# A change to a kernel

A Trainium2 kernel in raw Bass. Each change is traced through the code before it is run; then its result is given, and at the end why.

## The inputs

From the reference program:

~~~python
D_MODEL = 1024
BATCH = 1
SEQ = 1024
DEPTH = 2
MIX_WIDTH = D_MODEL
RWKV_WIDTH = MIX_WIDTH // 2
RWKV_HEAD = 64
RWKV_HEADS = RWKV_WIDTH // RWKV_HEAD
W_LORA = 64
A_LORA = 64
G_LORA = 128
LRU_WIDTH = MIX_WIDTH - RWKV_WIDTH
LRU_BLOCKS = 8
LRU_BLOCK = LRU_WIDTH // LRU_BLOCKS
LRU_CONV = 4
LRU_C = 8.0
S5_WIDTH = MIX_WIDTH
S5_GROUP = 16
S5_GROUPS = S5_WIDTH // S5_GROUP
S5_STATE = 64
D_FF = 2816
FFN_CONV = 3
NORM_EPS = 1e-6
GN_EPS = 64e-5
N_EVEN = (DEPTH + 1) // 2
N_ODD = DEPTH // 2
RWKV_SHIFT_COLS = 3 * RWKV_WIDTH + W_LORA + A_LORA + G_LORA
EVEN_IN_COLS = RWKV_SHIFT_COLS + 2 * LRU_WIDTH
kernel_name = "hybrid_rwkv7_rglru_s5_convffn"
~~~

The reference program's inputs, by name, type and shape:

~~~text
x: float32 [1, 1024, 1024]
e_norm_g: float32 [1, 1024]
e_w_in: float32 [1, 1024, 2816]
e_mu: float32 [1, 1792]
e_w0: float32 [1, 512]
e_w2: float32 [1, 64, 512]
e_a0: float32 [1, 512]
e_a2: float32 [1, 64, 512]
e_g2: float32 [1, 128, 512]
e_k_k: float32 [1, 512]
e_k_a: float32 [1, 512]
e_r_k: float32 [1, 8, 64]
e_ln_w: float32 [1, 512]
e_ln_b: float32 [1, 512]
e_conv_w: float32 [1, 4, 512]
e_conv_b: float32 [1, 512]
e_gate_a_w: float32 [1, 8, 64, 64]
e_gate_a_b: float32 [1, 512]
e_gate_x_w: float32 [1, 8, 64, 64]
e_gate_x_b: float32 [1, 512]
e_lru_lambda: float32 [1, 512]
e_w_out: float32 [1, 1024, 1024]
o_norm_g: float32 [1, 1024]
o_w_in: float32 [1, 1024, 1024]
o_A_re: float32 [1, 64, 64]
o_A_im: float32 [1, 64, 64]
o_log_dt: float32 [1, 64]
o_B_re: float32 [1, 64, 64, 16]
o_B_im: float32 [1, 64, 64, 16]
o_C_re: float32 [1, 64, 16, 64]
o_C_im: float32 [1, 64, 16, 64]
o_D: float32 [1, 1024]
o_w_glu: float32 [1, 1024, 2048]
f_norm_g: float32 [2, 1024]
f_w_up: float32 [2, 1024, 5632]
f_conv_w: float32 [2, 3, 5632]
f_conv_b: float32 [2, 5632]
f_w_down: float32 [2, 2816, 1024]
final_norm_g: float32 [1024]
~~~

## The kernel

This version passes the check below. Parts that the changes do not touch are left out, as marked.

~~~python
import math
from contextlib import ExitStack
import concourse.bass as bass
from concourse import mybir
F32 = mybir.dt.float32
F32R = mybir.dt.float32r
ALU = mybir.AluOpType
ACT = mybir.ActivationFunctionType
P = 128
D_MODEL = 1024
SEQ = 1024
HALF = 512
DT = D_MODEL // P
RW = 512
RT = RW // P
# ... lines 16 to 24 left out
CH = 128
# ... lines 26 to 45 left out
def trunk(nc, io, out):
# ... lines 47 to 63 left out
        def wait(self):
            self.eng.wait_ge(self.sem, self.loop + self.n)
# ... lines 66 to 83 left out
        def wait(self, eng, name, i, k=1, back=0):
            eng.wait_ge(sem(f"{self.tag}_{name}"), i * self.per[name] + ((2 - back) * self.per[name] + k))
        def up(self, ins, name):
            ins.then_inc(sem(f"{self.tag}_{name}"), 1)
# ... lines 88 to 108 left out
    class Dense:
# ... lines 110 to 125 left out
        def take_hi(self, act, kt, pair, par, first=0, end=None, held=0):
            pair, par = ((pair + (first + par) // 2), (first + par) % 2) if first else (pair, par)
            for k, n in self.chunks(kt)[first:end]:
                act.wait_ge(w_loaded[par], pair * 16 + 16)
                act.wait_ge(w_used, pair * 2 + (par + 1) - held)
                nc.scalar.copy(self.hi[:, par, 0:n, :], self.raw[:, par, 0:n, :]).then_inc(w_hi_done, 1)
                pair, par = (pair + 1, 0) if par else (pair, 1)
        def take_lo(self, pool, kt, pair, par, first=0, end=None):
# ... lines 134 to 152 left out
                        final = k + j == kt - 1 and w is self.lo
                        for h in range(2):
                            last = nc.tensor.matmul(acc[:, h * HALF:(h + 1) * HALF], w[:, par, j, :],
                                                    x[:, k + j, h * HALF:(h + 1) * HALF], start=first, stop=final)
                last.then_inc(w_used, 1)
                pair, par = (pair + 1, 0) if par else (pair, 1)
    def dense_credit_pool(pool):
        pool.sem_inc(w_lo_done, 2)
    def dense_credit_pe(pe):
        pe.sem_inc(w_used, 2)
    def dense_credit_dve(dve):
        dve.sem_inc(unit_free, 2)
    proj = ctx.enter_context(ExitStack())
    EV = 22
    CONV0, GATE0 = 14, 18
    LRU_TILES = EV - CONV0
    p_even = sb(proj, "p_even", [P, EV, SEQ])
    P_EVEN_AT = nc.sbuf_base - 4 * EV * SEQ
    LEVELS = 7
    level_mask = sb(proj, "level_mask", [P, LEVELS, P])
    causal = sb(proj, "causal", [P, 2, P])
    TOP_AT = P_EVEN_AT + 4 * 43968
    unscale = nc.alloc_sbuf_tensor_at("unscale", [P, 1], F32, offset=TOP_AT - 32)
    head_ones = nc.alloc_sbuf_tensor_at("head_ones", [P, P], F32, offset=TOP_AT)
    centre = nc.alloc_sbuf_tensor_at("centre", [P, P], F32, offset=TOP_AT + 4 * P)
    mid = nc.alloc_sbuf_tensor_at("mid", [P, RT], F32, offset=TOP_AT - 64)
    mid_scale = nc.alloc_sbuf_tensor_at("mid_scale", [P, 2, RT], F32, offset=TOP_AT - 96)
    end_scale = nc.alloc_sbuf_tensor_at("end_scale", [P, 2, RT], F32, offset=TOP_AT - 128)
    ones, lora_x, sig_g = (nc.alloc_sbuf_tensor_at(n, [P, CH], F32, offset=TOP_AT - 128 - 4 * CH * (k + 1))
                           for k, n in enumerate(("r_ones", "lora_x", "sig_g")))
    w_in = io["e_w_in"].rearrange("a (k p) n -> (a p) k n", p=P)
    names = ("decay", "logsum", "grow", "a", "kk", "ksq", "k2", "rk")
    flat_temps = p_even[:, 18:22, :].rearrange("p c t -> p (c t)")
    T = {n: flat_temps[:, HALF * k:HALF * (k + 1)].rearrange("p (i t) -> p i t", i=RT)
         for k, n in enumerate(names)}
    y_sq = T["ksq"]
    y_last, norm_last = T["grow"], T["a"]
    B_TOK, K_TOK, V_TOK = 0, 1, 2
# ... lines 191 to 205 stand in the diff
    def per_channel(name):
        return prm[:, COL[name]:COL[name] + RT].unsqueeze(2).to_broadcast([P, RT, CH])
    def over_tokens(ap, n=CH):
        return ap.unsqueeze(2).to_broadcast([P, RT, n])
    def tokens(first, n, c):
        return p_even[:, first:first + n, bass.ds(c * CH, CH)]
    def tt(out_, a, b, op):
        return nc.vector.tensor_tensor(out_, a, b, op)
    def psum4(ap):
        return ap.rearrange("p (i t) -> p i t", i=RT)
    def product4(bank, lhs, rhs, begin=True, end=True):
        for i in range(RT):
            last = nc.tensor.matmul(bank[:, i * CH:(i + 1) * CH], lhs(i), rhs(i), start=begin, stop=end,
                                    skip_group_check=not (begin and end))
        return last
    def lora_codes_pe(pe, c):
        pe.wait_ge(lora_loaded, 96 if c else 48)
        wait(pe, "lora_in", c, 2)
        wait(pe, "turned_kept", c, 3, back=1)
        for i in range(RT):
            for k in range(2):
                rows = slice(k * HEAD, (k + 1) * HEAD)
                last = nc.tensor.matmul(prep_ps[k][:, i * CH:(i + 1) * CH], lora_w[rows, i * P:(i + 1) * P],
                                        lora_x[rows, :], start=True, stop=True)
                if i == RT - 1:
                    up(last, "lora")
    def lora_gate_pe(pe, c):
        wait(pe, "lora_in", c, 3)
        wait(pe, "biased", c, 1)
        up(product4(prep_ps[0], lambda i: lora_g[:, i * P:(i + 1) * P], lambda i: sig_g[:, :]), "lora")
    def head_sums(bank, sq):
        return nc.tensor.matmul(bank[:, :], head_ones[:, :], sq, start=True, stop=True)
    def k_sum_pe(pe, c):
        wait(pe, "ksq", c)
        wait(pe, "biased", c, 2)
        up(head_sums(prep_ps[1], T["ksq"]), "k_sum")
    def bonus_pe(pe, c):
        wait(pe, "rk", c, 2)
        wait(pe, "g_kept", c)
        up(nc.tensor.matmul(prep_ps[0][:, :], head_ones[:, :], T["rk"], start=True, stop=True), "bonus_sum")
    def centre_pe(pe, c):
        wait(pe, "y", c)
        if isinstance(c, int) and c == last_chunk - 1:
            wait(pe, "turned_kept", c + 1, 2)
# ... lines 250 to 255 left out
    def turn_pe(pe, c, s, n):
        src = (b_t[:, s, :, :], k_t[:, s, :, :], v_now[:, :, :])[n]
        if n == B_TOK:
            if c:
                wait(pe, "bonus", c)
            wait(pe, "bk", c, 3 if c else 2)
        if n == K_TOK:
            wait(pe, "kk", c)
            wait(pe, "bk", c, 1 if c else 3)
        if n == V_TOK:
            wait(pe, "turned_kept", c, 1)
            wait(pe, "v_now", c)
        bank = prep_ps[n % 2]
        for i in range(RT):
            last = nc.tensor.transpose(bank[:, i * CH:(i + 1) * CH], src[:, i, :], ident[:, :])
        up(last, "turned")
    def scores_pe(pe, c, s, n):
        src = b_t if n < 2 else k_t
        if n == 0:
            wait(pe, "zr", c, 2)
            wait(pe, "bk", c, 3 if c else 2)
        if n == 1:
            wait(pe, "sa", c, 2, back=1)
        if n == 2:
            wait(pe, "state", c, 1, back=1)
            wait(pe, "y", c, back=1)
        if n == 3:
            wait(pe, "a_kept", c, 4)
            wait(pe, "first", c, 4)
        for j in range(2):
            i = 2 * (n % 2) + j
            for g in range(2):
                rows = slice(g * HEAD, (g + 1) * HEAD)
                last = nc.tensor.matmul(score_banks[n][g][:, j * 2 * CH:(j + 1) * 2 * CH], src[rows, s, i, :],
                                        zr[rows, s, i, :, :], start=True, stop=True)
                if j == 1:
                    up(last, "a_ps")
    def beside_zeros(bank, i, lhs, tile, **flags):
        rhs = rounded[:, tile:EYE + 2:EYE + 1 - tile, :] if i == 0 else rounded[:, 0:tile + 1:tile, :]
        at = max(i - 1, 0) * CH
        return nc.tensor.matmul(bank[:, at:at + 2 * CH], lhs, rhs, skip_group_check=True, **flags)
    def units(bank, lhs, rhs, **flags):
        return nc.tensor.matmul(bank, lhs, rhs, skip_group_check=True, **flags)
    X_AT, XT_AT, MX_AT = ([1 + (2 * k + g) * RT for g in range(2)] for k in range(3))
# ... lines 300 to 306 stand in the diff
                last = beside_zeros(banks[g][1], i, mx[g][:, i, :], EYE, start=g == 1 and i == 0, stop=i == RT - 1)
            up(last, f"x_ps{g}")
    def grow_pe(pe, c, k):
        for g in range(2):
# ... lines 311 to 317 stand in the diff
    def add4(bank, lhs, rhs_at):
        for i in range(RT):
            last = beside_zeros(bank, i, lhs[:, i, :], rhs_at + i, start=i == 0, stop=i == RT - 1)
        return last
    def close_pe(pe, c, k):
        for g in range(2):
# ... lines 324 to 330 stand in the diff
            up(add4(banks[g][2], mx[g], XT_AT[g]), f"x_ps{g}")
    def refine_pe(pe, c, s):
        for g in range(2):
            wait(pe, f"x{g}", c, LEVELS)
            wait(pe, "a_less", c, g + 1)
            for i in range(RT):
                last = units(banks[g][0][:, i * CH:(i + 1) * CH], a_b[g][:, i, 0, :],
                             x_inv[g][:, i, :].bitcast(F32), start=i == 0, stop=i == RT - 1)
# ... lines 339 to 344 stand in the diff
                cols = slice((2 * i + g) * HEAD, (2 * i + g + 1) * HEAD)
                nc.tensor.matmul(akv_banks[g][:, i * HEAD:(i + 1) * HEAD], a_k[g][:, i, 0, :], vt[:, cols],
                                 start=i == 0, stop=False, skip_group_check=True)
        for i in range(RT):
            for g in range(2):
                rows = slice(g * HEAD, (g + 1) * HEAD)
                last = nc.tensor.matmul(akv_banks[g][:, i * HEAD:(i + 1) * HEAD], zr[rows, s, i, 0, :],
                                        state_mid[rows, i, :], start=False, stop=i == RT - 1, skip_group_check=True)
        up(last, "akv_ps")
        for g in range(2):
            wait(pe, f"res{g}", c)
            wait(pe, f"xt{g}", c, LEVELS - 1)
            up(add4(banks[g][2], mx[g], XT_AT[g]), f"res_ps{g}")
    def sa_pe(pe, c):
        wait(pe, "akv", c, 2)
        for g in range(2):
            wait(pe, f"x_t{g}", c)
            for i in range(RT):
                h = 2 * i + g
                last = nc.tensor.matmul(sa_banks[g][:, i * HEAD:(i + 1) * HEAD], x_t[g][:, i, :],
                                        akv[:, h * HEAD:(h + 1) * HEAD], start=True, stop=True)
            up(last, "sa_ps")
    def head_place(bank, width, i, g):
        return bank[g * HEAD:(g + 1) * HEAD, i * width:(i + 1) * width]
    def by_heads(op):
        for i in range(RT):
            for g in range(2):
                last = op(i, g, slice((2 * i + g) * HEAD, (2 * i + g + 1) * HEAD), slice(g * HEAD, (g + 1) * HEAD))
        return last
    def y_before_pe(pe, c, s):
        by_heads(lambda i, g, cols, rows: nc.tensor.matmul(
            head_place(y_bank, CH, i, g), state_mid[rows, i, :], zr[rows, s, i, 1, :], start=i == 0, stop=False,
            skip_group_check=True))
        by_heads(lambda i, g, cols, rows: nc.tensor.matmul(
            head_place(y_bank, CH, i, g), by_token[:, V_TOK, cols], a_k[g][:, i, 1, :], start=False, stop=False,
            skip_group_check=True))
    def state_before_pe(pe, c):
        by_heads(lambda i, g, cols, rows: nc.tensor.matmul(
            head_place(state_bank, HEAD, i, g), by_token[:, K_TOK, cols], by_token[:, V_TOK, cols], start=i == 0,
            stop=False, skip_group_check=True))
    def tail_pe(pe, c):
# ... lines 386 to 389 left out
        up(by_heads(lambda i, g, cols, rows: nc.tensor.matmul(
            head_place(y_bank, CH, i, g), sa[:, cols], a_b[g][:, i, 1, :], start=False, stop=i == RT - 1,
            skip_group_check=True)), "y_ps")
    def codes_act(act, c):
        wait(act, "lora", c, 3, back=1)
        up(nc.scalar.activation(lora_x[0:HEAD, :], p_even[0:HEAD, 12, bass.ds(c * CH, CH)], ACT.Tanh), "lora_in")
        up(nc.scalar.activation(lora_x[HEAD:P, :], p_even[HEAD:P, 12, bass.ds(c * CH, CH)], ACT.Copy), "lora_in")
        up(nc.scalar.activation(sig_g[:, :], p_even[:, 13, bass.ds(c * CH, CH)], ACT.Sigmoid), "lora_in")
    def sigmoids_act(act, c):
        wait(act, "biased", c, 1)
        up(nc.scalar.activation(T["decay"], T["decay"], ACT.Sigmoid), "sigmoid")
        wait(act, "biased", c, 2)
        up(nc.scalar.activation(T["a"], T["a"], ACT.Sigmoid), "sigmoid")
    def square_act(act, c):
        wait(act, "kk_raw", c)
        if c:
            wait(act, "bonus", c, back=1)
            wait(act, "y_sum", c, back=3)
        up(nc.scalar.activation(T["ksq"], T["kk"], ACT.Square), "ksq")
    def gate_act(act, c):
        wait(act, "k2", c, 2)
        wait(act, "lora", c, 3)
        up(nc.scalar.activation(tokens(4, RT, c), psum4(prep_ps[0]), ACT.Copy), "g_kept")
    def exps_act(act, c, s, k):
        if k == 0:
            wait(act, "centred", c, 1)
            wait(act, "state_mid", c, back=2)
            up(nc.scalar.activation(mid_scale[:, s, :], mid[:, :], ACT.Exp, scale=-EXP_MINUS_HALF), "exps")
            up(nc.scalar.activation(T["grow"], T["logsum"], ACT.Exp, scale=EXP_MINUS_HALF), "exps")
        else:
            wait(act, "centred", c, 2)
            up(nc.scalar.activation(T["decay"], T["decay"], ACT.Exp, scale=-EXP_MINUS_HALF), "exps")
            up(nc.scalar.activation(T["logsum"], T["logsum"], ACT.Exp, scale=-EXP_MINUS_HALF), "exps")
    def logs_act(act, c, first=0, n=2):
        tile_ = norms[:, first:first + n, :, :]
        if first == 0:
            wait(act, "k_floor", c)
        if first + n == 2:
            wait(act, "y_floor", c, back=2)
        up(nc.scalar.activation(tile_, tile_, ACT.Ln, scale=SUM_SCALE), "roots")
    def roots_act(act, c, first=0, n=2):
        tile_ = norms[:, first:first + n, :, :]
        wait(act, "roots", c, 1)
        up(nc.scalar.activation(tile_, tile_, ACT.Exp, scale=-0.5, bias=unscale[:, 0:1]), "roots")
    def centred_act(act, c, last=False):
        wait(act, "yc_ps", c)
        if not last:
            wait(act, "k_sum", c + 1)
        wait(act, "out", c, 4, back=1)
        up(nc.scalar.activation(y_c[:, :, :], psum4(prep_ps[1]), ACT.Copy), "y_sq")
        up(nc.scalar.activation(y_sq[:, :, :], psum4(prep_ps[1]), ACT.Square), "y_sq")
    def turn_act(act, c, n):
# ... lines 442 to 447 stand in the diff
        if k:
            wait(act, "x_ps0", c, 2 * k + 1)
            up(nc.scalar.copy(x_inv_t[0][:, :, :], psum4(banks[0][2])), "xt0")
    def tail_act(act, c):
        wait(act, "akv_ps", c)
        for g in range(2):
            up(nc.scalar.copy(by_half[:, g, :, :], akv_banks[g].rearrange("p (i v) -> p i v", i=RT)), "akv")
    def sa_act(act, c):
        for g in range(2):
            wait(act, "sa_ps", c, g + 1)
            up(nc.scalar.copy(by_half[:, g, :, :], sa_banks[g].rearrange("p (i v) -> p i v", i=RT)), "sa")
    def y_act(act, c):
        wait(act, "y_ps", c)
        wait(act, "out", c, 4, back=1)
        if c == last_chunk:
            wait(act, "bk", c, 3)
        up(nc.scalar.copy(y_last if c == last_chunk else y_c[:, :, :], psum4(m[1][:, HALF:SEQ])), "y")
    def biased_dve(dve, c):
        wait(dve, "lora", c, 2)
        wait(dve, "zr", c, 1, back=1)
        up(tt(T["decay"], psum4(prep_ps[0]), per_channel("e_w0"), ALU.add), "biased")
        wait(dve, "bk", c, 2, back=1)
        up(tt(T["a"], psum4(prep_ps[1]), per_channel("e_a0"), ALU.add), "biased")
    def logsum_dve(dve, c):
        wait(dve, "sigmoid", c, 1)
        for i in range(RT):
            up(nc.vector.tensor_tensor_scan(T["logsum"][:, i, :], ones[:, :], T["decay"][:, i, :], 0.0,
                                            ALU.mult, ALU.add), "logsum")
        wait(dve, "logsum", c, RT)
        wait(dve, "exps", c, 1, back=1)
        up(nc.vector.tensor_copy(mid[:, :], T["logsum"][:, :, CH // 2 - 1]), "mids")
    def k2_dve(dve, c):
        wait(dve, "sigmoid", c, 2)
        wait(dve, "bk", c, 3, back=1)
        up(nc.vector.scalar_tensor_tensor(out=T["k2"], in0=T["a"], scalar=-1.0, in1=per_channel("e_k_a"),
                                          op0=ALU.add, op1=ALU.mult), "k2")
        wait(dve, "k2", c, 1)
        up(nc.vector.scalar_tensor_tensor(out=T["k2"], in0=T["k2"], scalar=1.0, in1=tokens(4, RT, c),
                                          op0=ALU.add, op1=ALU.mult), "k2")
    def floor_dve(dve, c):
        wait(dve, "k_sum", c)
        wait(dve, "kk", c, back=1)
        up(nc.vector.tensor_scalar(norms[:, 0, :, :], psum4(prep_ps[1]), 1e-24, None, ALU.max), "k_floor")
    def y_floor_dve(dve, c):
        wait(dve, "y_sum", c)
        wait(dve, "gn", c, back=1)
        up(nc.vector.tensor_scalar(norms[:, 1, :, :], psum4(prep_ps[1]), 1.0 / HEAD, GN_EPS,
                                   ALU.mult, ALU.add), "y_floor")
    def zr_dve(dve, c, s):
        wait(dve, "roots", c, 2)
        up(tt(T["kk"], T["kk"], norms[:, 0, :, :], ALU.mult), "kk")
        wait(dve, "kk", c)
        wait(dve, "exps", c, 4)
        wait(dve, "y_ps", c, back=2)
        up(nc.vector.scalar_tensor_tensor(out=zr[:, s, :, 0, :], in0=T["kk"], scalar=-1.0, in1=T["decay"],
                                          op0=ALU.mult, op1=ALU.mult), "zr")
    def r_dve(dve, c, s):
        wait(dve, "exps", c, 4)
        wait(dve, "y_ps", c, back=2)
        up(tt(zr[:, s, :, 1, :], tokens(0, RT, c), T["logsum"], ALU.mult), "zr")
    def ends_dve(dve, c, s):
        up(nc.vector.tensor_copy(end_scale[:, s, :], T["logsum"][:, :, CH - 1]), "ends")
    def bonus_dve(dve, c):
        wait(dve, "bonus_sum", c)
        wait(dve, "v_now", c)
        up(tt(tokens(8, RT, c), psum4(prep_ps[0]), v_now[:, :, :], ALU.mult), "bonus")
    def gn_dve(dve, c):
        wait(dve, "roots", c + 2, 2)
# ... lines 516 to 536 stand in the diff
            if k == 1:
                wait(dve, "first_t", c, g + 1)
            up(tt(mx[g][:, :, :], psum4(banks[g][0]),
                  level_mask[:, k, :].unsqueeze(1).to_broadcast([P, RT, CH]), ALU.mult), f"mx{g}")
    def level0_dve(dve, c):
        wait(dve, "x_ps1", c, 1)
        up(tt(x_inv[1][:, :, :], psum4(banks[1][1]), ident[:, :].unsqueeze(1).to_broadcast([P, RT, CH]), ALU.add), "x1")
    def close_dve(dve, c, k):
        wait(dve, "x_ps1", c, 2 * k)
        up(nc.vector.tensor_copy(x_inv[1][:, :, :], psum4(banks[1][1])), "x1")
        wait(dve, "x_ps1", c, 2 * k + 1)
        up(nc.vector.tensor_copy(x_inv_t[1][:, :, :], psum4(banks[1][2])), "xt1")
    def mid_state_dve(dve, c, s):
        wait(dve, "exps", c, 1)
        wait(dve, "state", c, 2, back=1)
        wait(dve, "y_ps", c, back=1)
        up(tt(state_mid[:, :, :], state[:, :, :], over_tokens(mid_scale[:, s, :], HEAD), ALU.mult), "state_mid")
    def res_dve(dve, c, g):
        wait(dve, f"res_ps{g}", c, 1)
        up(tt(mx[g][:, :, :], psum4(banks[g][0]), ident[:, :].unsqueeze(1).to_broadcast([P, RT, CH]), ALU.add),
           f"res{g}")
    def tail_dve(dve, c, s, more):
        res_dve(dve, c, 0)
        if more:
            r_dve(dve, c + 1, 1 - s)
        res_dve(dve, c, 1)
        if more:
            ends_dve(dve, c + 1, 1 - s)
            bonus_dve(dve, c + 1)
        for g in range(2):
            wait(dve, f"res_ps{g}", c, 2)
            up(tt(x_t[g][:, :, :], psum4(banks[g][2]), x_inv_t[g][:, :, :].bitcast(F32), ALU.add), f"x_t{g}")
        wait(dve, "s_ps", c)
        up(tt(state[:, :, :], state_mid[:, :, :], m[2][:, 0:RT * HEAD].rearrange("p (i v) -> p i v", i=RT),
              ALU.add), "state")
        wait(dve, "state", c, 1)
        up(tt(state[:, :, :], state[:, :, :], over_tokens(end_scale[:, s, :], HEAD), ALU.mult), "state")
    def ptt(pool, o, a, b, op, name):
        up(pool.tensor_tensor(o, a, b, op=op), name)
    def v_pool(pool, c):
        wait(pool, "bonus", c, back=1)
        wait(pool, "turned", c, 3, back=1)
        up(pool.tensor_copy(v_now[:, :, :], tokens(8, RT, c)), "v_now")
    def raw_pool(pool, c):
        wait(pool, "zr", c, 1, back=1)
        wait(pool, "bk", c, 3, back=1)
        ptt(pool, T["kk"], tokens(4, RT, c), per_channel("e_k_k"), ALU.mult, "kk_raw")
    def centre_pool(pool, c):
        wait(pool, "mids", c)
        ptt(pool, T["logsum"], T["logsum"], over_tokens(mid[:, :]), ALU.subtract, "centred")
        wait(pool, "centred", c, 1)
        ptt(pool, T["decay"], T["logsum"], T["decay"], ALU.subtract, "centred")
    def rk_pool(pool, c):
        wait(pool, "k2", c, 2)
        wait(pool, "bonus_sum", c, back=1)
        if c == 0:
            wait(pool, "kk", c)
        ptt(pool, T["rk"], tokens(0, RT, c), T["k2"], ALU.mult, "rk")
        wait(pool, "rk", c, 1)
        ptt(pool, T["rk"], T["rk"], per_channel("e_r_k"), ALU.mult, "rk")
    def k_pool(pool, c, s):
        wait(pool, "exps", c, 2)
        wait(pool, "a_ps", c, 8, back=2)
        wait(pool, "turned", c, 2, back=2)
        ptt(pool, k_t[:, s, :, :], T["k2"], T["grow"], ALU.mult, "bk")
    def b_pool(pool, c, s):
        wait(pool, "kk", c)
        wait(pool, "zr", c, 1)
        ptt(pool, T["kk"], T["kk"], T["a"], ALU.mult, "bk")
        wait(pool, "bk", c, 2)
        ptt(pool, b_t[:, s, :, :], T["kk"], T["grow"], ALU.mult, "bk")
    def a_zb_pool(pool, c):
        for g in range(2):
            wait(pool, "a_kept", c, 3 + g)
            wait(pool, f"mx_ps{g}", c, LEVELS - 1, back=1)
            ptt(pool, a_zb[g][:, :, :], a_b[g][:, :, 0, :],
                ident[:, :].unsqueeze(1).to_broadcast([P, RT, CH]), ALU.add, "a_zb")
    def a_less_pool(pool, c):
# ... lines 615 to 620 stand in the diff
            wait(pool, f"x_t{g}", c, back=1)
            ptt(pool, x_inv_t[g][:, :, :], mx[g][:, :, :].bitcast(F32),
                ident[:, :].unsqueeze(1).to_broadcast([P, RT, CH]), ALU.add, "first_t")
    def out_pool(pool, c):
        wait(pool, "gn", c)
        ptt(pool, y_c[:, :, :], y_c[:, :, :], per_channel("e_ln_w"), ALU.mult, "out")
        wait(pool, "out", c, 1)
        ptt(pool, y_c[:, :, :], y_c[:, :, :], per_channel("e_ln_b"), ALU.add, "out")
        wait(pool, "out", c, 2)
        ptt(pool, y_c[:, :, :], y_c[:, :, :], tokens(8, RT, c), ALU.add, "out")
        wait(pool, "out", c, 3)
        ptt(pool, tokens(0, RT, c), y_c[:, :, :], tokens(4, RT, c), ALU.mult, "out")
    def turn_of_pe(pe, c, s, more, late):
        turn_pe(pe, c, s, K_TOK)
        turn_pe(pe, c, s, V_TOK)
        for n in (1, 2):
            scores_pe(pe, c, s, n)
        if more:
            lora_codes_pe(pe, c + 1)
        scores_pe(pe, c, s, 3)
        level0_pe(pe, c)
        for k in range(1, LEVELS):
            grow_pe(pe, c, k)
            if more and k == 1:
                lora_gate_pe(pe, c + 1)
                k_sum_pe(pe, c + 1)
            if late and k == 2:
                centre_pe(pe, c - 1)
            if late and k == 3:
                y_sum_pe(pe, c - 1)
            if more and k == 6:
                bonus_pe(pe, c + 1)
            close_pe(pe, c, k)
        refine_pe(pe, c, s)
        y_before_pe(pe, c, s)
        if more:
            turn_pe(pe, c + 1, 1 - s, B_TOK)
        sa_pe(pe, c)
        state_before_pe(pe, c)
        if more:
            scores_pe(pe, c + 1, 1 - s, 0)
        tail_pe(pe, c)
    def turn_of_act(act, c, s, more, late):
        turn_act(act, c, K_TOK)
# ... lines 665 to 671 stand in the diff
                sigmoids_act(act, c + 1)
            if late and k == 2:
                centred_act(act, c - 1, not more)
            if more and k == 2:
                gate_act(act, c + 1)
            if k in (3, 4):
                half = logs_act if k == 3 else roots_act
                if more:
                    half(act, c + 1, 0, 2 if late else 1)
                else:
                    half(act, c + 1, 1, 1)
            if more and k == 4:
                exps_act(act, c + 1, 1 - s, 0)
            if more and k == 5:
                exps_act(act, c + 1, 1 - s, 1)
        tail_act(act, c)
        sa_act(act, c)
        if more:
            turn_act(act, c + 1, B_TOK)
        y_act(act, c)
    def turn_of_dve(dve, c, s, more, late):
        scores_dve(dve, c)
        level0_dve(dve, c)
        if c == 0:
            first_values_dve(dve)
        if more:
            biased_dve(dve, c + 1)
        for k in range(1, LEVELS):
            mask_dve(dve, c, k)
            if more and k == 1:
                floor_dve(dve, c + 1)
                logsum_dve(dve, c + 1)
            if more and k == 2:
                k2_dve(dve, c + 1)
            if k == 3:
                if late:
                    y_floor_dve(dve, c - 1)
                mid_state_dve(dve, c, s)
            if late and k == 5:
                gn_dve(dve, c - 1)
            if more and k == 6:
                zr_dve(dve, c + 1, 1 - s)
            close_dve(dve, c, k)
        tail_dve(dve, c, s, more)
    def turn_of_pool(pool, c, s, more, late):
        if more:
            raw_pool(pool, c + 1)
        a_zb_pool(pool, c)
        first_pool(pool, c)
        if more:
            v_pool(pool, c + 1)
        a_less_pool(pool, c)
# ... lines 724 to 729 stand in the diff
            out_pool(pool, c - 1)
    def all_turns(eng, turn_of):
        for c in range(NCH):
            turn_of(eng, c, c % 2, c < last_chunk, c > 0)
    first_w = flat_temps[:, HALF * 7:HALF * 8]
    lora_w, lora_g = first_w, flat_temps[:, HALF * 2:HALF * 3]
    norms = first_w.rearrange("p (k i t) -> p k i t", k=1, i=RT)
    lora_loaded, r_consts = sem("lora_loaded"), sem("r_consts")
    def load_lora(sp):
        sp.dma_start(lora_w[0:HEAD, :], io["e_w2"][0, :, :]).then_inc(lora_loaded, 16)
        sp.dma_start(lora_w[HEAD:P, :], io["e_a2"][0, :, :]).then_inc(lora_loaded, 16)
        sp.dma_start(lora_g[:, :], io["e_g2"][0, :, :]).then_inc(lora_loaded, 16)
    def first_zr_dve(dve):
        wait(dve, "roots", 0, 2)
        up(tt(T["kk"], T["kk"], norms[:, 0, :, :], ALU.mult), "kk")
        wait(dve, "exps", 0, 4)
        up(nc.vector.tensor_copy(end_scale[:, 0, :], T["logsum"][:, :, CH - 1]), "ends")
        wait(dve, "kk", 0)
        nc.vector.scalar_tensor_tensor(out=T["decay"], in0=T["kk"], scalar=-1.0, in1=T["decay"],
                                       op0=ALU.mult, op1=ALU.mult)
        wait(dve, "ends", 0)
        tt(T["logsum"], tokens(0, RT, 0), T["logsum"], ALU.mult)
    def first_keys_pool(pool):
        ptt(pool, T["a"], T["kk"], T["a"], ALU.mult, "bk")
        wait(pool, "bk", 0, 1)
        pool.tensor_tensor(T["a"], T["a"], T["grow"], op=ALU.mult)
        pool.tensor_tensor(T["k2"], T["k2"], T["grow"], op=ALU.mult)
    def first_bonus_act(act):
        wait(act, "bonus_sum", 0)
        nc.scalar.copy(T["ksq"], psum4(prep_ps[0]))
    def first_rows_dve(dve):
        up(nc.vector.tensor_copy(zr[:, 0, :, 0, :], T["decay"]), "zr")
        up(nc.vector.tensor_copy(zr[:, 0, :, 1, :], T["logsum"]), "zr")
    def first_rows_pool(pool):
        up(pool.tensor_copy(b_t[:, 0, :, :], T["a"]), "bk")
        up(pool.tensor_copy(k_t[:, 0, :, :], T["k2"]), "bk")
        pool.wait_ge(unit_free, 2 + EV)
        v_pool(pool, 0)
    def first_values_dve(dve):
        wait(dve, "v_now", 0)
        up(tt(tokens(8, RT, 0), T["ksq"], v_now[:, :, :], ALU.mult), "bonus")
    with ExitStack() as sc:
# ... lines 772 to 824 left out
        with nc.Block() as block:
# ... lines 826 to 878 left out
            def _(pool):
# ... lines 880 to 908 left out
                def causal_masks():
                    link.run(pool.memset(causal[:, :, :], 1.0))
                    for k in range(2):
                        link.run(pool.affine_select(out=causal[:, k, :], in_=causal[:, k, :], compare_op=ALU.is_ge, fill=0.0,
# ... lines 913 to 1008 left out
            def _(act):
# ... lines 1010 to 1041 left out
                def xn_hi_act(b):
                    for h in range(2):
                        act.wait_ge(x_scaled, 3 * b + h + 2)
                        nc.scalar.copy(xn_hi[:, KC * h:KC * h + KC, b * P:(b + 1) * P],
# ... lines 1046 to 1054 left out
                for b in range(TB):
# ... lines 1056 to 1058 left out
                    nc.scalar.copy(x_res[:, KC:DT, b * P:(b + 1) * P],
# ... lines 1060 to 1063 left out
                    nc.scalar.copy(x_root_wide[:, b % 2, :], spread_ps(b)).then_inc(x_kept, 1)
# ... lines 1065 to 1068 left out
                    if b in (4, 5):
                        act.wait_ge(w_loaded[b - 4], 32)
                        nc.scalar.copy(held_hi[:, b - 4, :, :], held_raw[:, b - 4, :, :]).then_inc(w_hi_done, 1)
                xn_hi_act(TB - 1)
                act.wait_ge(x_turned, 2 * TB + 2)
                nc.scalar.copy(prm[:, :].rearrange("p (k c) -> p k c", c=P), turned_prm).then_inc(x_hi, 1)
# ... lines 1075 to 1122 left out
            def _(dve):
# ... lines 1124 to 1188 left out
                def masks_dve():
# ... lines 1190 to 1192 left out
                    for k in range(LEVELS):
                        link.run(nc.vector.tensor_tensor(level_mask[:, k, :], same_block[:, k + 1, :], same_block[:, k, :],
                                                         ALU.subtract))
                    below = same_block[:, 0, :]
                    link.run(nc.vector.tensor_scalar(below, causal[:, 1, :], -1.0, 1.0, ALU.mult, ALU.add))
                    for k in range(LEVELS):
                        link.run(nc.vector.tensor_tensor(level_mask[:, k, :], level_mask[:, k, :],
                                                         below if k else causal[:, 0, :], ALU.mult))
                    link.run(nc.vector.tensor_tensor(level_mask[:, 1:LEVELS, :], level_mask[:, 1:LEVELS, :],
                                                     ident[:, :].unsqueeze(1).to_broadcast([P, LEVELS - 1, P]), ALU.add))
# ... lines 1203 to 1283 left out
    with ExitStack() as sc:
        lora_w = sb(sc, "lora_w", [P, RW])
        lora_g = sb(sc, "lora_g", [P, RW])
        v_now = sb(sc, "v_now", [P, RT, CH])
# ... lines 1288 to 1292 left out
        a_b = [sb(sc, f"a_b{g}", [P, RT, 2, CH]) for g in range(2)]
        a_k = [sb(sc, f"a_k{g}", [P, RT, 2, CH]) for g in range(2)]
        a_zb = [sb(sc, f"a_zb{g}", [P, RT, CH], F32R) for g in range(2)]
        rounded = sb(sc, "rounded", [P, 6 * RT + 3, CH], F32R)
        x_inv, x_inv_t, mx = ([rounded[:, 1 + (2 * k + g) * RT:1 + (2 * k + g + 1) * RT, :] for g in range(2)]
# ... lines 1298 to 1309 left out
        score_banks = ((m[0][:, 0:HALF], m[0][:, HALF:SEQ]), (m[1][:, 0:HALF], m[2][:, HALF:SEQ]),
                       (m[2][:, 0:HALF], m[1][:, HALF:SEQ]), (m[1][:, 0:HALF], m[2][:, HALF:SEQ]))
        eyes4 = eye.unsqueeze(1).to_broadcast([P, RT, CH])
# ... lines 1313 to 1407 left out
    class LateNorm:
# ... lines 1409 to 1450 left out
        def rows_dve(self, dve):
# ... lines 1452 to 1455 left out
            nc.vector.tensor_tensor(self.sq[0:TB, 0, :].rearrange("b (k t) -> b k t", t=P),
                                    rstd_rows[:, :].unsqueeze(1).to_broadcast(shape),
                                    ident[0:TB, 0:TB].unsqueeze(2).to_broadcast(shape), ALU.mult).then_inc(n_spread, 1)
# ... lines 1459 to 1464 left out
        def keep_act(self, act):
            act.wait_ge(n_wide, self.n + 1)
            nc.scalar.copy(spread[:, :], self.wide[:, :]).then_inc(ln_kept, 1)
    o_turned, o_kept, o_scaled, o_stored, o_half, o_added = (
        sem("o_" + n) for n in "turned kept scaled stored half added".split())
    class OutNorm(LateNorm):
# ... lines 1471 to 1548 left out
        def half_dve(self, dve, h, acc):
# ... lines 1550 to 1564 left out
            nc.vector.tensor_tensor(self.rows[:, first:first + TB // 2, c * P:(c + 1) * P],
                                    self.banks[c % 2][:, tokens_].rearrange("p (k c) -> p k c", c=P),
                                    part.unsqueeze(2).to_broadcast([P, TB // 2, P]), ALU.mult).then_inc(o_kept, 1)
# ... lines 1568 to 1599 left out
    class Ffn:
# ... lines 1601 to 1610 left out
        def __init__(self, layer, dn, down_acc, nm, after, groups, banks, early_at, late_at, raw_at, h_places, tables=None,
                     turns=False):
# ... lines 1613 to 1700 left out
        def cast_act(self, act, j, b):
            if b in ("low", "high"):
                self.after_sum(act, j, "t3")
                self.after_sum(act, j, "t4")
                nc.scalar.copy(self.some(self.early, self.late, j, b, 0),
# ... lines 1706 to 1711 left out
            nc.scalar.copy(self.x_hi(j, b), self.f32(j, b)).then_inc(x_cast, 1)
# ... lines 1713 to 1739 left out
        def w_hi_act(self, act, n):
# ... lines 1741 to 1749 left out
            nc.scalar.copy(self.ring_hi[n % 4], self.source(k)).then_inc(q_hi, 1)
# ... lines 1751 to 1791 left out
        def part_pe(self, pe, i, k, first=0, end=KC):
# ... lines 1793 to 1993 left out
        def snap_act(self, act, i, name):
# ... lines 1995 to 2003 left out
            nc.scalar.copy(self.kept_at(i, name), self.quarters(i)[place]).then_inc(q_snap, 1)
# ... lines 2005 to 2016 left out
        def h_hi_act(self, act, m):
            act.wait_ge(h_in[m % 4], self.in0[m % 4] + 16 * (m // 4 + 1))
            place = self.h_at[m]
            nc.scalar.copy(self.c_hi[place][:, :], self.c_f32[place][:, :]).then_inc(f_hi, 1)
# ... lines 2021 to 2025 left out
        def chunk_hi(self, act, g, j):
            pair, k, n = self.pair_chunks(g)[j]
            for s in range(2):
# ... lines 2029 to 2033 left out
                nc.scalar.copy(hi[:, 0:n, :], self.dn.raw[:, s, 0:n, :]).then_inc(w_hi_done, 1)
# ... lines 2035 to 2370 left out
    class Tables:
# ... lines 2372 to 2534 left out
        def double_turns(self, table, n, size):
            step = [P, S5_PAIRS, n]
            ck, sk = (V[x].unsqueeze(2).to_broadcast(step) for x in ("ck", "sk"))
# ... lines 2538 to 2548 left out
        def setup_dve(self, dve, c):
# ... lines 2550 to 2574 left out
            elif c == 3:
                wide = [P, S5_PAIRS, 16]
                q_re, q_im = (V[n].unsqueeze(2).to_broadcast(wide) for n in ("qre", "qim"))
# ... lines 2578 to 2598 left out
        def half_products_pool(self, pool, n):
            def pw(part):
                return power[:, part, 0:L5, 2 * n:2 * n + 2].unsqueeze(3).to_broadcast([P, L5, 2, 16])
            def over_k(part):
                return b_bar[:, part, 2 * n:2 * n + 2, :].unsqueeze(1).to_broadcast([P, L5, 2, 16])
# ... lines 2604 to 2623 left out
        def turns_pool(self, pool, i, part):
            pr = slice(4 * i, 4 * i + 4)
            step = [P, 4, 8, 16]
            cos, sin = (fine[:, k, pr, :].unsqueeze(2).to_broadcast(step) for k in range(2))
            far_cos, far_sin = (coarse[:, k, pr, :].unsqueeze(3).to_broadcast(step) for k in range(2))
# ... lines 2629 to 2645 left out
        def powers_dve(self, dve, n):
            pr = slice(2 * n, 2 * n + 2)
            def pw(part):
                return power[:, part, 0:K9, pr].unsqueeze(3).to_broadcast([P, K9, 2, 16])
            c_re, c_im, c_minus = (t[:, pr, :].unsqueeze(1).to_broadcast([P, K9, 2, 16])
# ... lines 2651 to 2691 left out
        def first_act(self, act, n):
# ... lines 2693 to 2696 left out
            for part in range(2):
                nc.scalar.copy(t_first[:, part, :, :, :],
                               t_gx[:, part, :, 0, :].unsqueeze(2).to_broadcast([P, 2, 4, 32])).then_inc(t_kept, 1)
            self.keep_states(act, n)
        def half_act(self, act, n):
            if n:
                act.wait_ge(t_filters_out, 32 * n)
            for q in range(2):
                act.wait_ge(t_pe, 4 * n + q + 1)
                nc.scalar.copy(t_in[:, q, :], self.turned[q][:, :]).then_inc(t_kept, 1)
            act.wait_ge(t_pe, 4 * n + 3)
            for r in range(4):
                rows = slice(32 * r, 32 * r + 32)
                nc.scalar.copy(t_fir[rows, :, 0, 32 * (3 - r):P].rearrange("p q (k c) -> p q k c", c=32),
                               self.k0[rows, :, 0:r + 1, :]).then_inc(t_kept, 1)
            act.wait_ge(t_pe, 4 * n + 4)
            nc.scalar.copy(t_fir[:, :, 1, :], self.k1[:, :, :]).then_inc(t_kept, 1)
# ... lines 2714 to 2742 left out
    with ExitStack() as sc:
# ... lines 2744 to 2746 left out
        y_ps = bank_b[:, :].rearrange("p (q h n) -> p q h n", q=4, h=2)
# ... lines 2748 to 2788 left out
        def hi_place(act, n):
            act.wait_ge(w_loaded[n % 2], 16 * (u_glu + n // 2) + 16)
            act.wait_ge(w_used, 2 * u_glu + n + 1)
            nc.scalar.copy(dn.hi[:, n % 2, :, :], dn.raw[:, n % 2, :, :]).then_inc(w_hi_done, 1)
# ... lines 2793 to 2820 left out
        def y_hi_act(act, k):
            nc.scalar.copy(c_hi[:, k, :], p_even[:, y_tiles[k], :]).then_inc(y_hi_done, 1)
# ... lines 2823 to 2833 left out
        def last_roots_act(act):
            wait(act, "y_floor", last_chunk)
            up(nc.scalar.activation(norm_last, norm_last, ACT.Ln, scale=SUM_SCALE), "roots")
            wait(act, "roots", last_chunk + 2, 1)
            up(nc.scalar.activation(norm_last, norm_last, ACT.Exp, scale=-0.5, bias=unscale[:, 0:1]), "roots")
# ... lines 2839 to 2841 left out
        def last_out_dve(dve):
            wait(dve, "roots", last_chunk + 2, 2)
            up(tt(y_last, y_last, norm_last, ALU.mult), "gn")
# ... lines 2845 to 2849 left out
            up(tt(y_last, y_last, tokens(8, RT, last_chunk), ALU.add), "out")
            wait(dve, "out", last_chunk, RT + 1)
            up(tt(tokens(0, RT, last_chunk), y_last, tokens(4, RT, last_chunk), ALU.mult), "out")
# ... lines 2853 to 2886 left out
        with nc.Block() as block:
# ... lines 2888 to 2995 left out
            def _(pe):
# ... lines 2997 to 3023 left out
                def filters_pe(i):
# ... lines 3025 to 3028 left out
                    for q in range(4):
                        own, far = fir[:, q, 0, :], fir[:, q, 1, :]
                        nc.tensor.matmul(y_ps[:, q, 0, :], own, u_now[:, s, q, 0, :], start=q % 2 == 0, stop=False, skip_group_check=True)
                        nc.tensor.matmul(y_ps[:, q, 1, :], own, u_now[:, s, q, 1, :], start=False, stop=False, skip_group_check=True)
                        last = nc.tensor.matmul(y_ps[:, q, 1, :], far, u_now[:, s, q, 0, :], start=False, stop=False,
                                                skip_group_check=True)
                    last.then_inc(s5_pe, 1)
                def output_pe(i):
                    pe.wait_ge(hx_read, 16 * (i + 1))
                    pe.wait_ge(s5_dve, 15 * (i + 1))
                    for q in range(4):
                        for h in range(2):
                            for part in range(2):
                                last = nc.tensor.matmul(y_ps[:, q, h, :],
# ... lines 3043 to 3089 left out
            def _(act):
# ... lines 3091 to 3113 left out
                def gelu_act(i):
# ... lines 3115 to 3117 left out
                    nc.scalar.activation(y_gelu[:, :, :, :], y_ps[:, :, :, :], ACT.Gelu_apprx_tanh).then_inc(s5_gelu, 1)
                    if i > DT - 3:
                        move_y(act, i, (0, 1))
                def keep_u(n):
# ... lines 3122 to 3125 left out
                    for q in range(4):
                        for r in range(4):
                            last = nc.scalar.copy(u_now[32 * r:32 * r + 32, n % 2, q, :, :], acc[32 * q:32 * q + 32, :, :, 3 - r])
                    last.then_inc(unit_free, 1)
                def keep_hi(k):
                    act.wait_ge(y_moved, 256 * (k + 1))
                    nc.scalar.copy(a_hi[:, k, :], y_s5[:, k, :]).then_inc(y_hi_done, 1)
# ... lines 3133 to 3193 left out
            def _(dve):
# ... lines 3195 to 3203 left out
                nc.vector.tensor_copy(s_rows[:, 2, :].rearrange("p (g n) -> p g n", g=2),
                                      dt_rows[:, :].unsqueeze(2).to_broadcast([S5_PAIRS, 2, 64])).then_inc(s_arg, 1)
# ... lines 3206 to 3224 left out
                def scan_first_dve(i):
                    done, up = 15 * i, scan_up
                    c_i, s_i = (rot[i % 2][:, :, k, :] for k in range(2))
                    up(nc.vector.tensor_copy(keep8[:, :, 1:N5], decay8[:, 4 * i:4 * i + 4].unsqueeze(2).to_broadcast([P, 4, N5 - 1])))
# ... lines 3229 to 3315 left out
~~~

## The check

Each version is built for the chip and then run in the instruction-level simulator with its race detector on. The run must end, and the outputs must be finite and agree with the reference within bounds. A version can fail by a data race, a semaphore race, a deadlock, NaN or inf, wrong values, a read of memory that it has not written, or a refusal by the build. The simulator fills memory that was never written with NaN and refuses most reads of bytes that still belong to an earlier tile. The race detector takes semaphore waits and drains, with what follows from them, as order. Queue order serves between TensorE's matmuls and transposes, except in the row-tile case below; on another engine it does not order a compute instruction's write after an earlier compute instruction's read, whatever the distance. It also counts as data races, when nothing orders them, two engines on one PSUM bank and 32-partition quadrant, reads included; two matmuls from different row tiles of one tiling mode into one bank and quadrant; and two Pool instructions in which different Q7 cores both read or both write the same 16 partitions, the cores being counted from each operand's start partition. A wait on an engine's compute instruction covers its earlier compute instructions. Most reads of SBUF or PSUM bytes last written under another tensor's name are refused, padding included.

## Change 1, to the kernel above

~~~diff
--- before.py
+++ after.py
@@ -191,15 +191,15 @@
     EYE = 6 * RT + 1
     SUM_SCALE = 65536.0
     R7 = Rounds("r", {
-        "act": {"lora_in": 3, "sigmoid": 2, "ksq": 1, "roots": 2, "g_kept": 1, "exps": 4, "turned_kept": 3,
+        "act": {"a_raw": 4, "lora_in": 3, "sigmoid": 2, "ksq": 1, "roots": 2, "g_kept": 1, "exps": 4, "turned_kept": 3,
                 "x0": 7, "xt0": 6, "akv": 2, "sa": 2, "y": 1, "y_sq": 2},
         "pe": {"lora": 3, "k_sum": 1, "bonus_sum": 1, "turned": 3, "a_ps": 8, "mx_ps0": 6, "mx_ps1": 6,
                "x_ps0": 13, "x_ps1": 13, "res_ps0": 2, "res_ps1": 2, "akv_ps": 1, "sa_ps": 2, "s_ps": 1,
                "y_ps": 1, "yc_ps": 1, "y_sum": 1},
         "dve": {"biased": 2, "logsum": 4, "mids": 1, "k2": 2, "k_floor": 1, "y_floor": 1, "kk": 1, "zr": 2,
-                "ends": 1, "bonus": 1, "a_kept": 8, "first": 4, "mx0": 6, "mx1": 6, "x1": 7, "xt1": 6, "res0": 1, "res1": 1,
+                "ends": 1, "bonus": 1, "a_kept": 4, "first": 4, "mx0": 6, "mx1": 6, "x1": 7, "xt1": 6, "res0": 1, "res1": 1,
                 "x_t0": 1, "x_t1": 1, "state_mid": 1, "state": 2, "gn": 1},
-        "pool": {"v_now": 1, "a_zb": 2, "a_less": 2, "kk_raw": 1, "centred": 2, "rk": 2, "bk": 3, "first_t": 2, "out": 4},
+        "pool": {"a_masked": 2, "v_now": 1, "a_zb": 2, "a_less": 2, "kk_raw": 1, "centred": 2, "rk": 2, "bk": 3, "first_t": 2, "out": 4},
     })
     last_chunk = NCH - 1
     start, wait, up = R7.start, R7.wait, R7.up
@@ -300,7 +300,10 @@
     def level0_pe(pe, c):
         for g in range(2):
             wait(pe, "first", c, 3 + g)
-            wait(pe, "a_kept", c, 4 if g == 0 else 5)
+            if g == 0:
+                wait(pe, "a_kept", c, 4)
+            else:
+                wait(pe, "a_raw", c, 1)
             if g == 0:
                 units(banks[g][1], eye, eyes4, start=True, stop=False)
             for i in range(RT):
@@ -311,7 +314,8 @@
             wait(pe, f"x{g}", c, k)
             if k == 1:
                 wait(pe, "a_zb", c, g + 1)
-                wait(pe, "a_kept", c, 4 if g == 0 else 6)
+                if g == 1:
+                    wait(pe, "a_raw", c, 2)
             for i in range(RT):
                 last = beside_zeros(banks[g][0], i, a_zb[g][:, i, :], X_AT[g] + i, start=i == 0, stop=i == RT - 1)
             up(last, f"mx_ps{g}")
@@ -324,7 +328,7 @@
             wait(pe, f"mx{g}", c, k)
             if k == 1:
                 wait(pe, "first_t", c, g + 1)
-                wait(pe, "a_kept", c, 7 + g)
+                wait(pe, "a_raw", c, 3 + g)
             else:
                 wait(pe, f"xt{g}", c, k - 1)
             up(add4(banks[g][1], x_inv_t[g], MX_AT[g]), f"x_ps{g}")
@@ -339,6 +343,7 @@
             up(last, f"res_ps{g}")
         wait(pe, "akv", c, 2, back=1)
         wait(pe, "state_mid", c)
+        wait(pe, "a_masked", c, 2)
         vt = by_token[:, V_TOK, :]
         for i in range(RT):
             for g in range(2):
@@ -442,6 +447,13 @@
         wait(act, "turned", c, n + 1)
         wait(act, ("s_ps", "s_ps", "y_ps")[n], c, back=1)
         up(nc.scalar.copy(by_token[:, n, :], prep_ps[n % 2][:, :]), "turned_kept")
+    def raw_act(act, c, n):
+        wait(act, "a_ps", c, 2 * n + 2)
+        if n == 2:
+            wait(act, "y_ps", c, back=1)
+        for g in range(2):
+            up(nc.scalar.copy(a_k[g][:, 2 * (n - 2):2 * (n - 2) + 2, :, :].rearrange("p i a t -> p (i a t)"),
+                              score_banks[n][g]), "a_raw")
     def level_act(act, c, k):
         wait(act, "x_ps0", c, 2 * k if k else 1)
         up(nc.scalar.copy(x_inv[0][:, :, :], psum4(banks[0][1])), "x0")
@@ -516,21 +528,20 @@
         up(tt(y_c[:, :, :], y_c[:, :, :], norms[:, 1, :, :], ALU.mult), "gn")
     def scores_dve(dve, c):
         mask = causal[:, :, :].rearrange("p a t -> p (a t)").unsqueeze(1).to_broadcast([P, 2, 2 * CH])
-        for n in range(4):
+        for n in range(2):
             wait(dve, "a_ps", c, 2 * n + 2)
             if n == 0:
                 wait(dve, "y_ps", c, back=1)
                 wait(dve, "a_zb", c, 2, back=1)
             for g in range(2):
-                dst = (a_b if n < 2 else a_k)[g][:, 2 * (n % 2):2 * (n % 2) + 2, :, :]
+                dst = a_b[g][:, 2 * n:2 * n + 2, :, :]
                 up(tt(dst.rearrange("p i a t -> p i (a t)"),
                       score_banks[n][g].rearrange("p (i a) -> p i a", i=2), mask, ALU.mult), "a_kept")
-            if n < 2:
-                for g in range(2):
-                    wait(dve, f"res_ps{g}", c, 2, back=1)
-                    up(tt(mx[g][:, 2 * n:2 * n + 2, :],
-                          score_banks[n][g].rearrange("p (i a t) -> p i a t", i=2, a=2)[:, :, 0, :],
-                          level_mask[:, 0, :].unsqueeze(1).to_broadcast([P, 2, CH]), ALU.mult), "first")
+            for g in range(2):
+                wait(dve, f"res_ps{g}", c, 2, back=1)
+                up(tt(mx[g][:, 2 * n:2 * n + 2, :],
+                      score_banks[n][g].rearrange("p (i a t) -> p i a t", i=2, a=2)[:, :, 0, :],
+                      level_mask[:, 0, :].unsqueeze(1).to_broadcast([P, 2, CH]), ALU.mult), "first")
     def mask_dve(dve, c, k):
         for g in range(2):
             wait(dve, f"mx_ps{g}", c, k)
@@ -615,6 +626,11 @@
         for g in range(2):
             ptt(pool, a_b[g][:, :, 0, :], a_b[g][:, :, 0, :],
                 ident[:, :].unsqueeze(1).to_broadcast([P, RT, CH]), ALU.subtract, "a_less")
+    def a_mask_pool(pool, c):
+        for g in range(2):
+            wait(pool, "a_raw", c, 3 + g)
+            ptt(pool, a_k[g][:, :, :, :], a_k[g][:, :, :, :],
+                causal[:, :, :].unsqueeze(1).to_broadcast([P, RT, 2, CH]), ALU.mult, "a_masked")
     def first_pool(pool, c):
         for g in range(2):
             wait(pool, "first", c, 3 + g)
@@ -665,7 +681,10 @@
         turn_act(act, c, V_TOK)
         if more:
             codes_act(act, c + 1)
+        raw_act(act, c, 2)
+        if more:
             square_act(act, c + 1)
+        raw_act(act, c, 3)
         for k in range(LEVELS):
             level_act(act, c, k)
             if more and k == 0:
@@ -724,6 +743,8 @@
         if more:
             centre_pool(pool, c + 1)
             rk_pool(pool, c + 1)
+        a_mask_pool(pool, c)
+        if more:
             k_pool(pool, c + 1, 1 - s)
             b_pool(pool, c + 1, 1 - s)
         if late:
~~~

### Trace

1. Hunks in order.
- The `R7` table adds `a_raw` (act, 4) and `a_masked` (pool, 2), and takes `a_kept` from 8 to 4.
- `level0_pe`, group 1: wait `a_kept` 5 becomes `a_raw` 1.
- `grow_pe`, k = 1: the group 0 wait is dropped, and group 1 waits `a_raw` 2.
- `close_pe`, k = 1: `a_kept` 7+g becomes `a_raw` 3+g.
- `refine_pe` gains a wait on `a_masked` 2.
- New `raw_act` copies score banks n = 2, 3 into `a_k`.
- `scores_dve` keeps only n = 0, 1, into `a_b` and `mx`.
- New `a_mask_pool` multiplies `a_k` by `causal` in place.
- `turn_of_act` places raw 2 before `square_act` and raw 3 after it.
- `turn_of_pool` places the mask after `rk_pool` and before `k_pool`.

2. Counting. `wait` compares against `i*per + (2-back)*per + k`. With `a_kept` at 4, chunk 0 needs 8+k and chunk 3 needs 20+k. `scores_dve` now increments 2 × 2 = 4 times per chunk, so the table matches. `raw_act` increments 2 per call over two calls, giving 4. The Pool mask gives 2. The remaining printed `a_kept` waits use 4 (`scores_pe` n = 3), 4 (`level0_pe`) and 3+g (`a_zb_pool`). With n = 0 giving 1, 2 and n = 1 giving 3, 4, they mean what they meant before. The body of `start` and lines 386 to 389 of `tail_pe` are left out.

3. Which bank does each replaced wait free? `score_banks[2]` is m2 low and m1 high; `score_banks[3]` is m1 low and m2 high. The old numbers 5, 6, 7, 8 were (n=2,g=0), (n=2,g=1), (n=3,g=0), (n=3,g=1). `raw_act` runs n = 2 then 3, g inside, so `a_raw` 1, 2, 3, 4 are the same four reads. 5→1, 6→2 and 7+g→3+g map one for one. The definition of `banks` is left out, but whichever bank each wait protected, the same score bank has been read by the new count.

4. The dropped group 0 wait in `grow_pe` was `a_kept` 4. PE already executed `wait(pe, "a_kept", c, 4)` at g == 0 of `level0_pe` in the same chunk. Nothing is lost.

5. Is PSUM shared by two engines at once? ACT reads m2 low and m1 high for n = 2, while DVE may still be on n = 0, 1 in m0, m1 low and m2 high: disjoint banks. PE writes n = 3 into m1 low and m2 high after `a_kept` 4 and `first` 4, and ACT reads those only after `a_ps` 8. While ACT reads n = 3, PE can be in `level0_pe`; group 1 uses the bank freed by `a_raw` 1, which by the old wait was m2 low. DVE's `level0_dve` reads that bank after `x_ps1`, which follows `a_raw` 1. No overlap is left. For chunk c+1, `scores_pe` n = 2 waits on `state` and `y` of c, and n = 1 on `sa` of c, all after PE's `close_pe` waits on `a_raw`.

6. Shapes. `a_k[g][:, 0:2, :, :]` flattened is 2·2·128 = 512 columns, against a 512-column half of m. n = 2 fills i = 0, 1 and n = 3 fills i = 2, 3, as `2 * (n % 2)` did. ScalarE may read PSUM and write SBUF. The Pool op has only SBUF operands: `a_k` and `causal` as `[P, RT, 2, CH]` with a zero step on RT, a partition dim plus three. All start at partition 0, so each Q7 core keeps its own 16 partitions.

7. Is the mask applied over complete data? Group 0 waits `a_raw` 3, which covers the group 0 copies 1 and 3. Group 1 waits 4, covering 2 and 4. The product is raw score times causal, the same fp32 multiply as DVE made from PSUM. Both slots a = 0, 1 are masked, as before. An infinite raw score would have met a zero in the old form too.

8. Readers of `a_k`. `refine_pe` reads slot 0 for akv, and `y_before_pe` reads slot 1. Both follow `wait(pe, "a_masked", c, 2)` in PE's stream. The earlier matmuls of `refine_pe` read `a_b` and `x_inv`, not `a_k`.

9. Can ACT overwrite `a_k` of chunk c too early at chunk c+1? `raw_act` n = 2 waits `y_ps` with back=1. On TensorE, matmuls complete in program order, so `y_ps` covers both readers. PE waited `a_masked` 2 before issuing them, so the Pool in-place write of c is also behind `y_ps`. n = 3 comes later on ACT behind the same wait. Chunk 0 passes the back wait on the starting credit; DVE used the same wait for its first write.

10. Deadlock at chunk 0, where the placement matters. ACT: turn K, turn V, `codes_act(1)`, raw 2, `square_act(1)`, raw 3. `square_act(1)` waits `bonus` of 0, raised by `first_values_dve` after `level0_dve`, which needs `x_ps1` 1. PE needs `a_raw` 1 for that, and raw 2 has already run. `level0_pe` does not need raw 3. PE reaches `scores_pe` 3 through `lora_codes_pe(1)`, which needs `lora_in` 2 from `codes_act(1)`, before raw 2. `a_ps` 8 therefore comes, the bonus comes, ACT does raw 3 and then `level_act`, and `grow_pe` finds `x0`. The split order is what closes this loop.

11. A middle chunk, c = 3. `bonus` of 3 was raised in DVE's tail of chunk 2. `kk_raw` of 4 is Pool's first act and needs only `zr` and `bk` of 3. `ksq` of 4 precedes raw 3; PE's `k_sum_pe` sits after the k = 1 grow, which needs `a_raw` 2 and `x0`, both reachable.

12. Pool. Before the mask stand `centre_pool` (`mids`, DVE k = 1) and `rk_pool` (`k2`, DVE k = 2). Neither needs `refine_pe`. `a_raw` 4 is long there. `k_pool` and `b_pool` follow and feed `turn_pe` B, after refine on PE. On the last chunk `more` is false, so the mask runs directly and `out_pool` comes after it. No cycle forms.

13. Waits removed with the DVE block: DVE no longer waits on `a_ps` 6 and 8. Its next PSUM reads have their own waits: `x_ps1` 1 in `level0_dve` and `lora` 2 in `biased_dve`. The waits on `y_ps` and `a_zb` at n = 0 guard `a_b` and remain. Did PE use `a_kept` 8 to cover later DVE work? Its `mx{g}` waits in `close_pe` are later in DVE's stream and stronger.

14. Resources. Two more semaphores are taken out of the 256 on the core, of which some are reserved. The total in use cannot be formed from the printed lines. No SBUF or PSUM is added. `causal` is allocated in `proj`, as is `p_even`, and was read by DVE in every chunk, so it still holds its own data.

15. Weighing. No certain fault was met. The riskiest new access is ACT's overwrite of `a_k` across chunks with the Pool multiply between; it is closed by `wait(act, "y_ps", c, back=1)` together with `wait(pe, "a_masked", c, 2)`. The next is the chunk 0 cycle through `bonus`, closed by raw 2 standing before `square_act`. What remains is the unseen semaphore total and left-out lines. The forecast is that this version passes.

Verdict before the run: it passes the check (chance of passing: 87 in 100).

### Result

The version passed the check.

## Why change 1 passed

A near version deadlocked:

~~~text
DeadlockException: Deadlock detected!
simulate(): machine quiescent with 15 timeline(s) still parked — deadlock:
  Core 0: DVE waits for PE, PE waits for ACT, ACT waits for DVE.
  The program has branches, so an instruction said to be still to come may never run.
  Core 0: DVE is stuck at I-3268 (TensorTensor, kernel.py:213): r_x_ps1 (Sem167) is 26 and must be >= 27. PE I-4641 (Matmult, kernel.py:296) would add 1, but comes 3 instructions after I-4638, where PE is stuck; 103 more instructions would add to it.
[cut]
~~~

From that version to this one:

~~~diff
--- before.py
+++ after.py
@@ -682,7 +682,8 @@
         if more:
             codes_act(act, c + 1)
+        raw_act(act, c, 2)
+        if more:
             square_act(act, c + 1)
-        for n in (2, 3):
-            raw_act(act, c, n)
+        raw_act(act, c, 3)
         for k in range(LEVELS):
             level_act(act, c, k)
~~~

The easiest place to break was ACT's order in `turn_of_act` at chunk 0. `square_act(act, c + 1)` runs `wait(act, "bonus", c, back=1)`, which asks for chunk 0's bonus. `first_values_dve` raises it, and on DVE that follows `level0_dve`, which waits `x_ps1` 1. In `level0_pe`, group 1 now waits `a_raw` 1, an increment made by `raw_act(act, c, 2)`.

This version issues that call before `square_act`, so the chain has no way back to itself. Raw 3 may follow, because `level0_pe` needs only `a_raw` 1.

The near version ran both raw calls after `square_act`. Its message gives the cycle DVE, PE, ACT, DVE. `r_x_ps1` stands at 26 and needs 27: with 13 per round, 0·13 + 2·13 + 1 = 27, which is chunk 0. PE is stuck 3 instructions before the Matmult that adds 1, likely at the first of group 1's four matmuls, on `a_raw` 1. ACT's wait is in the cut part; likely it is `bonus`.

The deciding rule comes from the code: each engine's stream stops at its first unmet wait, so the increment must stand ahead of a wait that depends on it. The message confirms the cycle.

The trace in hindsight. The forecast was right. Step 10 decided it: it followed ACT through `square_act(1)`, `bonus`, `first_values_dve`, `level0_dve` and `x_ps1` 1 back to `a_raw` 1, and found that raw 2 "has already run". That is the near version's cycle, found before its message was shown.

The threshold 27 agrees with the formula recounted in step 2. Steps 3 and 5 inferred the bank behind each old wait because the definition of `banks` is left out, and step 14 left the semaphore total open. The pass settles these for the build and the simulator only; a run on a chip is not run.

To carry over. When a copy moves to another engine and its semaphore replaces an old one, check every wait ahead of the copy in the new engine's stream, at the first chunk above all, for a chain that leads back to a consumer of that copy.
